# A change to a kernel

A Trainium2 kernel in Tile. Each change is traced through the code before it is run; then its result is given, and at the end why.

## The inputs

From the reference program:

~~~python
D_MODEL = 1024
BATCH = 1
SEQ = 256
DEPTH = 1
MEM_LEN = 256
DA_HEADS = 8
DA_DK = D_MODEL // (2 * DA_HEADS)
DA_DV = 2 * DA_DK
Q_BLOCK = 128
RET_HEADS = 4
RET_DV = D_MODEL // RET_HEADS
RET_DK = RET_DV // 2
RET_CHUNK = 128
MEM_HEADS = 4
MEM_DH = D_MODEL // MEM_HEADS
N_BRANCH = 3
BRANCH_W = D_MODEL
N_GROUPS = 4
EXPERTS_PER_GROUP = 4
N_EXPERTS = N_GROUPS * EXPERTS_PER_GROUP
EXPERT_TOPK = 2
D_FF_EXPERT = D_MODEL // 2
DEEPNORM_ALPHA = (2.0 * DEPTH) ** 0.25
DEEPNORM_BETA = (8.0 * DEPTH) ** -0.25
EPS = 1e-5
SPLIT_SIZES = (DA_HEADS * 2 * DA_DK, DA_HEADS * 2 * DA_DK, DA_HEADS * DA_DV,
               RET_HEADS * RET_DK, RET_HEADS * RET_DK, RET_HEADS * RET_DV, RET_HEADS * RET_DV,
               MEM_HEADS * MEM_DH, N_BRANCH * D_MODEL)
SPLIT_POINTS = tuple(int(v) for v in np.cumsum(SPLIT_SIZES)[:-1])
IN_WIDTH = int(sum(SPLIT_SIZES))
VALUE_SLOTS = (2, 5)
kernel_name = 'hybrid_diffattn_retention_memxattn_hmoe_deepnorm'
~~~

The reference program's inputs, by name, type and shape:

~~~text
x: float32 [1, 256, 1024]
mem: float32 [1, 256, 1024]
w_in: float32 [1, 1024, 10240]
b_gate: float32 [1, 3072]
w_mem_kv: float32 [1, 1024, 2048]
da_lambda: float32 [1, 4, 64]
da_norm_g: float32 [1, 128]
ret_gn_g: float32 [1, 1024]
ret_gn_b: float32 [1, 1024]
w_branch: float32 [1, 3, 1024, 1024]
w_o: float32 [1, 1024, 1024]
ln1_g: float32 [1, 1024]
ln1_b: float32 [1, 1024]
w_rg: float32 [1, 1024, 4]
b_rg: float32 [1, 4]
w_re: float32 [1, 1024, 16]
b_re: float32 [1, 16]
w1: float32 [1, 16, 1024, 512]
w3: float32 [1, 16, 1024, 512]
w2: float32 [1, 16, 512, 1024]
ln2_g: float32 [1, 1024]
ln2_b: float32 [1, 1024]
~~~

## The kernel

This version passes the check below.

~~~python
import math
from contextlib import ExitStack
import concourse.bass as bass
import concourse.tile as tile
from concourse import mybir
from concourse._compat import with_exitstack
from concourse.masks import make_identity
F32 = mybir.dt.float32
F32R = mybir.dt.float32r
I32 = mybir.dt.int32
AF = mybir.ActivationFunctionType
OP = mybir.AluOpType
AX = mybir.AxisListType
PSUM = bass.MemoryType.PSUM
T, D = 256, 1024
KC = D // 128
NT = T // 128
ALPHA = 2.0 ** 0.25
EPS = 1e-5
LAM0 = 0.2
DA_H, RET_H, MEM_H = 8, 4, 4
NE = 16
FF = 512
SLOTS = 64
BIG = 1e30
RAW_BUFS = 5
HL_BUFS = 5
FALLBACK = True
class Weights:
    def __init__(self, nc, pools, blocks):
        self.nc = nc
        self.raw_p, self.hl_p = pools
        self.halves = [h for b in blocks for h in b]
        self.n = 2 * len(self.halves)
        self.raw, self.hl = {}, {}
        self.loaded = 0
        self.ready = 0
    def load(self, upto):
        while self.loaded < min(upto, len(self.halves)):
            t = self.raw_p.tile([128, 4, 512], F32, name="raw")
            src = self.halves[self.loaded]
            dst = t if src.shape[1] == 4 else t.rearrange("p (a b) n -> p a (b n)", a=2)
            self.nc.sync.dma_start(dst, src)
            self.raw[self.loaded] = t
            self.loaded += 1
    def split(self, upto):
        nc = self.nc
        while self.ready < min(upto, self.n):
            j = self.ready
            r = self.raw[j // 2][:, 2 * (j % 2):2 * (j % 2) + 2, :]
            hi = self.hl_p.tile([128, 2, 512], F32R, name="hi")
            lo = self.hl_p.tile([128, 2, 512], F32R, name="lo")
            nc.scalar.copy(hi, r)
            nc.vector.tensor_sub(lo, r, hi)
            self.hl[j] = (hi, lo)
            self.ready += 1
            if j % 2 == 1:
                del self.raw[j // 2]
                self.load(j // 2 + 1 + RAW_BUFS)
def half_views(w):
    v = w.rearrange("(k p) n -> p k n", p=128)
    n = v.shape[1]
    return [v[:, i:i + 4, :] for i in range(0, n, 4)]
@with_exitstack
def tile_block(
    ctx: ExitStack,
    tc: tile.TileContext,
    xT: bass.AP,
    memT: bass.AP,
    x: bass.AP,
    w_in: bass.AP,
    w_mem_kv: bass.AP,
    cols: bass.AP,
    da_lambda: bass.AP,
    w_branch: bass.AP,
    w_o: bass.AP,
    ln: bass.AP,
    w_r: bass.AP,
    b_r: bass.AP,
    w1: bass.AP,
    w3: bass.AP,
    w2: bass.AP,
    out: bass.AP,
):
    nc = tc.nc
    ctx.enter_context(tc.manual_schedule())
    consts = ctx.enter_context(tc.tile_pool(name="consts", bufs=1))
    reg = ctx.enter_context(tc.tile_pool(name="reg", bufs=1))
    raw_p = ctx.enter_context(tc.tile_pool(name="rawp", bufs=RAW_BUFS))
    hl_p = ctx.enter_context(tc.tile_pool(name="hlp", bufs=HL_BUFS))
    work = ctx.enter_context(tc.tile_pool(name="work", bufs=2))
    tags = {"mp": ("wA", 3), "daz": ("wA", 3), "sig": ("wB", 3), "mpT": ("wB", 3), "daT": ("wC", 2), "dao": ("wC", 2),
            "daa": ("wD", 2)}
    def temp(shape, name, dt=F32):
        tag, bufs = tags[name]
        return work.tile(shape, dt, name=name, tag=tag, bufs=bufs)
    small = ctx.enter_context(tc.tile_pool(name="small", bufs=3))
    psum = ctx.enter_context(tc.tile_pool(name="psum", bufs=4, space=PSUM))
    def region(i, shape, dt=F32, name="r"):
        return reg.tile(shape, dt, name=f"{name}_{i}", tag=f"R{i}")
    def bank(tag, shape, bufs=4):
        t = psum.tile([128, 512], F32, name=tag, tag=tag, bufs=bufs)
        if shape is None:
            return t
        a, b = shape
        return t.rearrange("p (a b) -> p a b", a=a)
    win = w_in[0]
    wkv = w_mem_kv[0]
    wbr = w_branch[0]
    def block(w, c0):
        return half_views(w[:, c0:c0 + 512])
    names, blocks = [], []
    def add(kind, g, src, c0):
        names.append((kind, g))
        blocks.append(block(src, c0))
    for i in range(2):
        add("mk", i, wkv, 512 * i)
        add("mq", i, win, 6144 + 512 * i)
        add("mv", i, wkv, 1024 + 512 * i)
    for i in range(2):
        add("dq", i, win, 512 * i)
        add("dk", i, win, 1024 + 512 * i)
        add("dv", i, win, 2048 + 512 * i)
    add("rq", 0, win, 3072)
    add("rk", 0, win, 3584)
    for i in range(2):
        add("rv", i, win, 4096 + 512 * i)
    for n in (2, 0, 1):
        if n == 1:
            for i in range(2):
                add("rg", i, win, 5120 + 512 * i)
        for i in range(2):
            add(f"g{n}", i, win, 7168 + 1024 * n + 512 * i)
        for i in range(2):
            add(f"b{n}", i, wbr[n], 512 * i)
    wo_l = block(w_o[0], 0)
    wo_r = block(w_o[0], 512)
    blocks.append([wo_l[0], wo_r[0]])
    blocks.append([wo_l[1], wo_r[1]])
    n1 = 4 * len(blocks)
    def expert_blocks(e):
        a = half_views(w1[0, e])
        b = half_views(w3[0, e])
        v = w2[0, e].rearrange("(k p) n -> p k n", p=128)
        return a, b, [v[:, 0:2, :], v[:, 2:4, :]]
    ex = [expert_blocks(e) for e in range(NE)]
    blocks.append(ex[0][0])
    for e in range(NE):
        blocks.append(ex[e][1])
        if e + 1 < NE:
            blocks.append(ex[e + 1][0])
        blocks.append(ex[e][2])
    W = Weights(nc, (raw_p, hl_p), blocks)
    cols_t = consts.tile([128, 24 + 8 + 8 + 1], F32, name="cols_t")
    mraw = raw_p.tile([128, KC, T], F32, name="raw")
    nc.sync.dma_start(mraw, memT.rearrange("(k p) t -> p k t", p=128))
    W.load(1)
    xraw = raw_p.tile([128, KC, T], F32, name="raw")
    nc.sync.dma_start(xraw, xT.rearrange("(k p) t -> p k t", p=128))
    W.load(RAW_BUFS - 2)
    nc.scalar.dma_start(cols_t, cols)
    lam_t = temp([128, 4, 64], "daz")
    nc.scalar.dma_start(lam_t, bass.AP(tensor=da_lambda.tensor, offset=da_lambda.offset, ap=[[0, 128], [1, 256]]))
    br_t = consts.tile([128, 20], F32, name="br_t")
    nc.scalar.dma_start(br_t, bass.AP(tensor=b_r.tensor, offset=b_r.offset, ap=[[0, 128], [1, 20]]))
    def split_to(hi, lo, src, step):
        n = src.shape[1]
        for k in range(0, n, step):
            nc.scalar.copy(hi[:, k:k + step], src[:, k:k + step])
            nc.vector.tensor_sub(lo[:, k:k + step], src[:, k:k + step], hi[:, k:k + step])
    mh = region(2, [128, KC, T], F32R, "mh")
    ml = region(3, [128, KC, T], F32R, "ml")
    split_to(mh, ml, mraw, 2)
    xh = region(0, [128, KC, T], F32R, "xh")
    xl = region(1, [128, KC, T], F32R, "xl")
    ident = consts.tile([128, 128], F32, name="ident")
    make_identity(nc, ident)
    fold = consts.tile([128, 64], F32, name="fold")
    nc.gpsimd.tensor_add(fold, ident[:, 0:64], ident[:, 64:128])
    dist = consts.tile([128, 384], F32, name="dist")
    nc.gpsimd.iota(dist[:, 0:256], pattern=[[-1, 256]], base=128, channel_multiplier=1, allow_small_or_imprecise_dtypes=True)
    nc.gpsimd.affine_select(out=dist[:, 0:256], in_=dist[:, 0:256], pattern=[[-1, 256]], compare_op=OP.is_ge,
                            fill=BIG, base=128, channel_multiplier=1)
    nc.gpsimd.tensor_copy(dist[:, 256:384], dist[:, 128:256])
    rel = temp([128, 256], "daa")
    nc.gpsimd.iota(rel, pattern=[[1, 256]], base=0, channel_multiplier=-1, allow_small_or_imprecise_dtypes=True)
    nc.gpsimd.affine_select(out=rel, in_=rel, pattern=[[1, 256]], compare_op=OP.is_ge, fill=1e5, base=0,
                            channel_multiplier=-1)
    decay = consts.tile([128, RET_H, 256], F32, name="decay")
    for h in range(RET_H):
        nc.scalar.activation(decay[:, h, :], rel, AF.Exp, scale=math.log(1.0 - 2.0 ** (-5.0 - h)))
    before = consts.tile([128, 128], F32, name="before")
    nc.gpsimd.memset(before, 1.0)
    nc.gpsimd.affine_select(out=before, in_=before, pattern=[[1, 128]], compare_op=OP.is_gt, fill=0.0, base=0,
                            channel_multiplier=-1)
    ones = consts.tile([128, 128], F32, name="ones")
    nc.gpsimd.memset(ones, 1.0)
    mhalf = consts.tile([128, 2], F32, name="mhalf")
    nc.gpsimd.memset(mhalf, -0.5)
    slot1 = consts.tile([128, SLOTS], F32, name="slot1")
    nc.gpsimd.iota(slot1, pattern=[[1, SLOTS]], base=1, channel_multiplier=0, allow_small_or_imprecise_dtypes=True)
    lprod = temp([128, 2, 64], "daT")
    nc.vector.tensor_mul(lprod, lam_t[:, 0:4:2, :], lam_t[:, 1:4:2, :])
    lsum = small.tile([128, 2], F32, name="lsum", bufs=1)
    nc.vector.reduce_sum(lsum, lprod, axis=AX.X)
    lexp = small.tile([128, 2], F32, name="lexp", bufs=1)
    nc.scalar.activation(lexp, lsum, AF.Exp)
    neglam = consts.tile([128, 1], F32, name="neglam")
    nc.vector.tensor_sub(neglam, lexp[:, 1:2], lexp[:, 0:1])
    nc.vector.tensor_scalar(neglam, neglam, -LAM0, None, op0=OP.add)
    W.split(2)
    split_to(xh, xl, xraw, 2)
    del mraw, xraw
    W.load(RAW_BUFS)
    W.split(HL_BUFS)
    mm = {}
    def stationary(j, first, hi, lo, ah, al, k0):
        if first:
            mm[j // 4] = [bank("mm", (2, 256)) for _ in range(2)]
        for kk in range(2):
            k = k0 + kk
            for c in range(4):
                p = mm[j // 4][c // 2][:, c % 2, :]
                cs = slice(c * 128, c * 128 + 128)
                for i, (w, a) in enumerate(((hi, ah), (hi, al), (lo, ah))):
                    nc.tensor.matmul(p, w[:, kk, cs], a[:, k, :], start=(k == 0 and i == 0 and c % 2 == 0),
                                     stop=(k == KC - 1 and i == 2), skip_group_check=True)
    def moving(j, first, hi, lo, ah, al, k0):
        if first:
            mm[j // 4] = [bank("mm", None) for _ in range(2)]
        for kk in range(2):
            k = k0 + kk
            for t in range(NT):
                p = mm[j // 4][t]
                ts = slice(t * 128, t * 128 + 128)
                for i, (w, a) in enumerate(((hi, ah), (lo, ah), (hi, al))):
                    nc.tensor.matmul(p, a[:, k, ts], w[:, kk, :], start=(k == 0 and i == 0),
                                     stop=(k == KC - 1 and i == 2))
    R = {}
    R["mk"] = region(4, [128, KC, T], name="mk")
    R["mq"] = region(6, [128, KC, T], name="mq")
    R["mv"] = region(5, [128, NT, D], name="mv")
    def copy_out(dst, src, scale, eng):
        if eng == 0:
            nc.scalar.activation(dst, src, AF.Copy, scale=scale)
        elif scale == 1.0:
            nc.vector.tensor_copy(dst, src)
        else:
            nc.vector.tensor_scalar(dst, src, scale, None, op0=OP.mult)
    def evac_T(key, g, banks, scale):
        for i, p in enumerate(banks):
            c = 4 * g + 2 * i
            copy_out(R[key][:, c:c + 2, :], p, scale, i)
    def evac_rows(key, g, banks):
        for t, p in enumerate(banks):
            copy_out(R[key][:, t, 512 * g:512 * g + 512], p, 1.0, t)
    def evac(kind, g, banks):
        if kind in ("mk", "rq", "dk"):
            evac_T(kind, g, banks, 1.0)
        elif kind == "mq":
            evac_T(kind, g, banks, 256.0 ** -0.5)
        elif kind == "dq":
            evac_T(kind, g, banks, 64.0 ** -0.5)
        elif kind == "rk":
            evac_T(kind, g, banks, 128.0 ** -0.5)
        elif kind in ("mv", "dv", "rv"):
            evac_rows(kind, g, banks)
        elif kind == "rg":
            for i, p in enumerate(banks):
                c = 4 * g + 2 * i
                s = temp([128, 2, 256], "sig")
                nc.scalar.activation(s, p, AF.Sigmoid)
                nc.vector.tensor_mul(s, s, p)
                nc.vector.tensor_mul(R["yr"][:, c:c + 2, :], s, R["yr"][:, c:c + 2, :])
        elif kind[0] == "g":
            n = int(kind[1])
            if g == 0:
                R["gate"] = region(2, [128, KC, T], name="gate")
            for i in range(4):
                c = 4 * g + i
                nc.scalar.activation(R["gate"][:, c, :], banks[i // 2][:, i % 2, :], AF.Sigmoid,
                                     bias=cols_t[:, 8 * n + c:8 * n + c + 1])
        elif kind[0] == "b":
            n = int(kind[1])
            for i, p in enumerate(banks):
                c = slice(4 * g + 2 * i, 4 * g + 2 * i + 2)
                if n == 2:
                    nc.vector.tensor_mul(R["merged"][:, c, :], R["gate"][:, c, :], p)
                else:
                    s = temp([128, 2, 256], "sig")
                    nc.vector.tensor_mul(s, R["gate"][:, c, :], p)
                    nc.vector.tensor_add(R["merged"][:, c, :], R["merged"][:, c, :], s)
                if n == 1:
                    nc.scalar.copy(R["oh"][:, c, :], R["merged"][:, c, :])
                    nc.vector.tensor_sub(R["ol"][:, c, :], R["merged"][:, c, :], R["oh"][:, c, :])
    side = {}
    def at(slot, f, *a):
        side.setdefault(slot, []).append((f, a))
    def rsqrt_eps(dst, src, scale=1.0):
        nc.vector.tensor_scalar(dst, src, scale, EPS, op0=OP.mult, op1=OP.add)
        nc.gpsimd.tensor_tensor(dst, dst, mhalf[:, 0:dst.shape[1]], op=OP.pow)
    M = {}
    def mem_scores(h, t):
        if t == 0:
            M[h, "s"] = bank("sd", (2, 256))
        for i in range(2):
            nc.tensor.matmul(M[h, "s"][:, t, :], R["mq"][:, 2 * h + i, t * 128:t * 128 + 128],
                             R["mk"][:, 2 * h + i, :], start=(i == 0), stop=(i == 1))
    def mem_softmax(h):
        s = M.pop((h, "s"))
        st = small.tile([128, 4, 2], F32, name="mst")
        nc.vector.reduce_max(st[:, 0, :], s, axis=AX.X)
        nc.vector.tensor_scalar(st[:, 1, :], st[:, 0, :], -1.0, None, op0=OP.mult)
        p = temp([128, 2, 256], "mp")
        for t in range(NT):
            nc.scalar.activation(p[:, t, :], s[:, t, :], AF.Exp, bias=st[:, 1, t:t + 1], accum_out=st[:, 2, t:t + 1])
        nc.vector.reciprocal(st[:, 3, :], st[:, 2, :])
        for t in range(NT):
            nc.vector.tensor_scalar(p[:, t, :], p[:, t, :], st[:, 3, t:t + 1], None, op0=OP.mult)
        M[h, "p"] = p
    def mem_transpose(h):
        p = M.pop((h, "p"))
        b = bank("sd", (2, 256))
        for m in range(2):
            for t in range(NT):
                nc.tensor.transpose(b[:, m, t * 128:t * 128 + 128], p[:, t, m * 128:m * 128 + 128], ident)
        pT = temp([128, 2, 256], "mpT")
        nc.scalar.copy(pT, b)
        M[h, "pT"] = pT
    def mem_av(h, e):
        if e == 0:
            M[h, "y"] = bank("sd", (2, 256))
        for m in range(2):
            c = 256 * h + 128 * e
            nc.tensor.matmul(M[h, "y"][:, e, :], R["mv"][:, m, c:c + 128], M[h, "pT"][:, m, :],
                             start=(m == 0), stop=(m == 1))
        if e == 1:
            y = M.pop((h, "y"))
            if h == 0:
                R["ym"] = region(7, [128, KC, T], name="ym")
            nc.vector.tensor_copy(R["ym"][:, 2 * h:2 * h + 2, :], y)
    A = {}
    slopes = [2.0 ** (-8.0 * (h + 1.0) / DA_H) for h in range(DA_H)]
    def da_scores(h):
        s = [bank("sd", None) for _ in range(2)]
        for c in range(2):
            ps = slice(64 * c, 64 * c + 64)
            nc.tensor.matmul(s[c][:, 0:256], R["dq"][ps, h, 128:256], R["dk"][ps, h, :], start=True, stop=True)
        for c in range(2):
            ps = slice(64 * c, 64 * c + 64)
            nc.tensor.matmul(s[c][:, 256:384], R["dq"][ps, h, 0:128], R["dk"][ps, h, 0:128], start=True, stop=True)
        z = temp([128, 2, 384], "daz")
        for c in range(2):
            nc.vector.scalar_tensor_tensor(z[:, c, :], dist, -slopes[h], s[c][:, 0:384], op0=OP.mult, op1=OP.add)
        A[h, "z"] = z
    def da_softmax(h):
        z = A[h, "z"]
        st = small.tile([128, 4, 4], F32, name="dst")
        nc.vector.reduce_max(st[:, 0, 0:2], z[:, :, 0:256], axis=AX.X)
        nc.vector.reduce_max(st[:, 0, 2:4], z[:, :, 256:384], axis=AX.X)
        nc.vector.tensor_scalar(st[:, 1, :], st[:, 0, :], -1.0, None, op0=OP.mult)
        for i in range(4):
            ks = slice(0, 256) if i < 2 else slice(256, 384)
            nc.scalar.activation(z[:, i % 2, ks], z[:, i % 2, ks], AF.Exp, bias=st[:, 1, i:i + 1],
                                 accum_out=st[:, 2, i:i + 1])
        A[h, "st"] = st
    def da_combine(h):
        z, st = A.pop((h, "z")), A.pop((h, "st"))
        nc.vector.reciprocal(st[:, 3, :], st[:, 2, :])
        nc.vector.tensor_scalar(st[:, 0, 0:4:2], st[:, 3, 1:4:2], neglam, None, op0=OP.mult)
        a = temp([128, 384], "daa")
        for t, ks in ((0, slice(0, 256)), (1, slice(256, 384))):
            nc.vector.tensor_scalar(a[:, ks], z[:, 1, ks], st[:, 0, 2 * t:2 * t + 1], None, op0=OP.mult)
            nc.vector.scalar_tensor_tensor(a[:, ks], z[:, 0, ks], st[:, 3, 2 * t:2 * t + 1], a[:, ks],
                                           op0=OP.mult, op1=OP.add)
        A[h, "a"] = a
    def da_transpose(h):
        a = A.pop((h, "a"))
        b = bank("sd", None)
        for i in range(3):
            nc.tensor.transpose(b[:, i * 128:i * 128 + 128], a[:, i * 128:i * 128 + 128], ident)
        aT = temp([128, 384], "daT")
        nc.scalar.copy(aT, b[:, 0:384])
        A[h, "aT"] = aT
    def da_av(h):
        aT = A.pop((h, "aT"))
        vs = slice(128 * h, 128 * h + 128)
        b = bank("sd", None)
        nc.tensor.matmul(b[:, 0:128], aT[:, 256:384], R["dv"][:, 0, vs], start=True, stop=True)
        for m in range(2):
            nc.tensor.matmul(b[:, 128:256], aT[:, 128 * m:128 * m + 128], R["dv"][:, m, vs], start=(m == 0),
                             stop=(m == 1))
        st = small.tile([128, 2], F32, name="dss")
        o = temp([128, 2, 128], "dao")
        for t in range(NT):
            nc.scalar.activation(o[:, t, :], b[:, 128 * t:128 * t + 128], AF.Square, accum_out=st[:, t:t + 1])
        rs = small.tile([128, 2], F32, name="drs")
        rsqrt_eps(rs, st, 1.0 / 128)
        for t in range(NT):
            nc.vector.tensor_scalar(o[:, t, :], b[:, 128 * t:128 * t + 128], rs[:, t:t + 1], None, op0=OP.mult)
        A[h, "o"] = o
    def da_out(h):
        o = A.pop((h, "o"))
        b = bank("sd", None)
        for t in range(NT):
            nc.tensor.transpose(b[:, 128 * t:128 * t + 128], o[:, t, :], ident)
        if h == 0:
            R["yd"] = region(6, [128, KC, T], name="yd")
        nc.vector.tensor_scalar(R["yd"][:, h, :], b[:, 0:256], cols_t[:, 40:41], 1.0 - LAM0, op0=OP.mult, op1=OP.mult)
    G = {}
    def ret_scores(h):
        b = bank("sd", None)
        nc.tensor.matmul(b[:, 0:256], R["rk"][:, h, 0:128], R["rq"][:, h, :], start=True, stop=True)
        nc.tensor.matmul(b[:, 256:384], R["rk"][:, h, 128:256], R["rq"][:, h, 128:256], start=True, stop=True)
        s = temp([128, 384], "daa")
        nc.vector.tensor_mul(s[:, 0:256], b[:, 0:256], decay[:, h, :])
        nc.vector.tensor_mul(s[:, 256:384], b[:, 256:384], decay[:, h, 0:128])
        G[h, "s"] = s
    def ret_av(h):
        s = G.pop((h, "s"))
        vs = slice(256 * h, 256 * h + 256)
        b = bank("sd", (2, 256))
        nc.tensor.matmul(b[:, 0, :], s[:, 0:128], R["rv"][:, 0, vs], start=True, stop=True)
        nc.tensor.matmul(b[:, 1, :], s[:, 128:256], R["rv"][:, 0, vs], start=True, stop=False)
        nc.tensor.matmul(b[:, 1, :], s[:, 256:384], R["rv"][:, 1, vs], start=False, stop=True)
        o = temp([128, 2, 256], "mp")
        for t in range(NT):
            bs = small.tile([128, 6], F32, name="bns")
            mv = small.tile([128, 2], F32, name="bnm")
            rs = small.tile([128, 1], F32, name="bnr")
            nc.vector.bn_stats(bs, b[:, t, :])
            nc.vector.bn_aggr(mv, bs)
            rsqrt_eps(rs, mv[:, 1:2])
            nc.vector.tensor_scalar(o[:, t, :], b[:, t, :], mv[:, 0:1], rs, op0=OP.subtract, op1=OP.mult)
        G[h, "o"] = o
    def ret_out(h):
        o = G.pop((h, "o"))
        b = bank("sd", (2, 256))
        for e in range(2):
            for t in range(NT):
                nc.tensor.transpose(b[:, e, t * 128:t * 128 + 128], o[:, t, e * 128:e * 128 + 128], ident)
        if h == 0:
            R["yr"] = region(10, [128, KC, T], name="yr")
        for e in range(2):
            c = 2 * h + e
            nc.scalar.activation(R["yr"][:, c, :], b[:, e, :], AF.Identity, scale=cols_t[:, 24 + c:25 + c],
                                 bias=cols_t[:, 32 + c:33 + c])
    slot = {}
    for gi, (kind, g) in enumerate(names):
        slot[kind, g] = 4 * gi
    def done(kind, g):
        return slot[kind, g] + 4
    for h in range(MEM_H):
        s = done("mv", 0) + 4 * h if h < 2 else done("mv", 1) + 4 * (h - 2)
        at(s, mem_scores, h, 0)
        at(s + 1, mem_scores, h, 1)
        at(s + 1, mem_softmax, h)
        at(s + 4, mem_transpose, h)
        at(s + 6, mem_av, h, 0)
        at(s + 7, mem_av, h, 1)
    for h in range(DA_H):
        s = done("dv", 0) + 3 * h if h < 4 else done("dv", 1) + 3 * (h - 4)
        at(s, da_scores, h)
        at(s + 1, da_softmax, h)
        at(s + 2, da_combine, h)
        at(s + 4, da_transpose, h)
        at(s + 6, da_av, h)
        at(s + 9, da_out, h)
    for h in range(RET_H):
        s = done("rv", 1) + 2 + 3 * h
        at(s, ret_scores, h)
        at(s + 2, ret_av, h)
        at(s + 5, ret_out, h)
    def split_y(key):
        R["fh"] = region(8, [128, KC, T], F32R, name="fh")
        R["fl"] = region(9, [128, KC, T], F32R, name="fl")
        src = R[key]
        for k in range(0, KC, 2):
            nc.scalar.copy(R["fh"][:, k:k + 2, :], src[:, k:k + 2, :])
            nc.vector.tensor_sub(R["fl"][:, k:k + 2, :], src[:, k:k + 2, :], R["fh"][:, k:k + 2, :])
    def start_group(kind, g):
        if g:
            return
        if kind == "dq":
            R["dq"] = region(2, [128, KC, T], name="dq")
            R["dk"] = region(3, [128, KC, T], name="dk")
            R["dv"] = region(8, [128, NT, D], name="dv")
        elif kind == "rq":
            t = region(4, [128, KC, T], name="rqk")
            R["rq"], R["rk"] = t[:, 0:4, :], t[:, 4:8, :]
        elif kind == "rv":
            R["rv"] = region(5, [128, NT, D], name="rv")
        elif kind == "b2":
            R["merged"] = region(3, [128, KC, T], name="merged")
        elif kind == "b1":
            R["oh"] = region(0, [128, KC, T], F32R, "oh")
            R["ol"] = region(1, [128, KC, T], F32R, "ol")
    def pre_group(kind, g):
        if g:
            return
        if kind == "b2":
            split_y("ym")
        elif kind == "b0":
            split_y("yd")
        elif kind == "b1":
            split_y("yr")
    nproj = 4 * len(names)
    for j in range(nproj):
        kind, g = names[j // 4]
        first = j % 4 == 0
        if first:
            start_group(kind, g)
        hi, lo = W.hl[j]
        if kind[0] == "m" and kind != "mq":
            ah, al = mh, ml
        elif kind[0] == "b":
            ah, al = R["fh"], R["fl"]
        else:
            ah, al = xh, xl
        f = moving if kind in ("mv", "dv", "rv") else stationary
        f(j, first, hi, lo, ah, al, 2 * (j % 4))
        del W.hl[j]
        if j % 4 == 3:
            evac(kind, g, mm.pop(j // 4))
        W.split(j + 1 + HL_BUFS)
        for fn, a in side.pop(j, []):
            fn(*a)
        if j % 4 == 2 and j + 2 < nproj:
            pre_group(*names[j // 4 + 1])
    assert not side
    xt = []
    for t in range(NT):
        xt.append(reg.tile([128, D], F32, name=f"xt{t}", tag=f"R7{t}"))
        nc.scalar.dma_start(xt[t], x[0, t * 128:t * 128 + 128, :])
    ln1 = region(4, [128, 2, D], name="ln1")
    nc.scalar.dma_start(ln1, bass.AP(tensor=ln.tensor, offset=ln.offset, ap=[[0, 128], [1, 2 * D]]))
    wr_t = temp([128, KC, 20], "mpT")
    nc.scalar.dma_start(wr_t, w_r.rearrange("(k p) n -> p k n", p=128))
    z = [[bank("mm", None) for _ in range(2)] for _ in range(NT)]
    x1 = region(6, [128, NT, D], name="x1")
    x1h = region(8, [128, NT, D], F32R, "x1h")
    x1l = region(9, [128, NT, D], F32R, "x1l")
    x1T = region(2, [128, KC, T], name="x1T")
    L = small.tile([128, NT, 20], F32, name="L", bufs=1)
    def wo_mm(i, t):
        hi, lo = W.hl[nproj + i]
        hf = (i // 2) % 2
        for kk in range(2):
            k = 4 * (i // 4) + 2 * (i % 2) + kk
            ts = slice(t * 128, t * 128 + 128)
            for n, (w, a) in enumerate(((hi, R["oh"]), (lo, R["oh"]), (hi, R["ol"]))):
                nc.tensor.matmul(z[t][hf], a[:, k, ts], w[:, kk, :], start=(k == 0 and n == 0),
                                 stop=(k == KC - 1 and n == 2))
    def layer_norm(dst, src, gb):
        st = small.tile([128, 2, 6], F32, name="lnst")
        mv = small.tile([128, 2], F32, name="lnmv")
        rs = small.tile([128, 1], F32, name="lnrs")
        for h in range(2):
            nc.vector.bn_stats(st[:, h, :], src[:, 512 * h:512 * h + 512])
        nc.vector.bn_aggr(mv, st)
        rsqrt_eps(rs, mv[:, 1:2])
        for h in range(2):
            hs = slice(512 * h, 512 * h + 512)
            nc.vector.tensor_scalar(src[:, hs], src[:, hs], mv[:, 0:1], rs, op0=OP.subtract, op1=OP.mult)
            nc.vector.tensor_mul(src[:, hs], src[:, hs], gb[:, 0, hs])
            nc.vector.tensor_add(dst[:, hs], src[:, hs], gb[:, 1, hs])
    def ln1_tile(t):
        for h in range(2):
            hs = slice(512 * h, 512 * h + 512)
            nc.vector.scalar_tensor_tensor(xt[t][:, hs], xt[t][:, hs], ALPHA, z[t][h], op0=OP.mult, op1=OP.add)
        layer_norm(x1[:, t, :], xt[t], ln1)
        for h in range(2):
            hs = slice(512 * h, 512 * h + 512)
            nc.scalar.copy(x1h[:, t, hs], x1[:, t, hs])
    def logits_tile(t):
        for h in range(2):
            b = bank("sd", (4, 128))
            for i in range(4):
                k = 4 * h + i
                nc.tensor.transpose(b[:, i, :], x1[:, t, k * 128:k * 128 + 128], ident)
            nc.scalar.copy(x1T[:, 4 * h:4 * h + 4, t * 128:t * 128 + 128], b)
        b = bank("sd", None)
        for k in range(KC):
            nc.tensor.matmul(b[:, 0:20], x1T[:, k, t * 128:t * 128 + 128], wr_t[:, k, :], start=(k == 0),
                             stop=(k == KC - 1))
        nc.vector.tensor_add(L[:, t, :], b[:, 0:20], br_t)
        nc.vector.tensor_sub(x1l[:, t, :], x1[:, t, :], x1h[:, t, :])
    for i in range(4):
        for t in range(NT):
            wo_mm(i, t)
        del W.hl[nproj + i]
        W.split(nproj + i + 1 + HL_BUFS)
    for i in range(4, 8):
        wo_mm(i, 0)
    ln1_tile(0)
    for i in range(4, 8):
        wo_mm(i, 1)
    ln1_tile(1)
    logits_tile(0)
    logits_tile(1)
    for i in range(4, 8):
        del W.hl[nproj + i]
    W.split(nproj + 8 + HL_BUFS)
    n_done = [nproj + 8]
    def st_tile(shape, name):
        return small.tile(shape, F32, name=name, bufs=1)
    rank4 = st_tile([128, 4], "rank4")
    nc.gpsimd.iota(rank4, pattern=[[-1, 4]], base=4, channel_multiplier=0, allow_small_or_imprecise_dtypes=True)
    rank_b = rank4[:, None, :].to_broadcast([128, NT, 4])
    def first_max(v, mx, oh):
        nc.vector.reduce_max(mx, v, axis=AX.X)
        nc.vector.tensor_tensor(oh, v, mx[:, :, None].to_broadcast([128, NT, 4]), op=OP.is_equal)
        nc.vector.tensor_mul(oh, oh, rank_b)
        f = small.tile([128, NT], F32, name="fm")
        nc.vector.reduce_max(f, oh, axis=AX.X)
        nc.vector.tensor_tensor(oh, oh, f[:, :, None].to_broadcast([128, NT, 4]), op=OP.is_equal)
    gmax, goh = st_tile([128, NT], "gmax"), st_tile([128, NT, 4], "goh")
    first_max(L[:, :, 0:4], gmax, goh)
    gex, gsum = st_tile([128, NT, 4], "gex"), st_tile([128, NT], "gsum")
    nc.vector.tensor_sub(gex, L[:, :, 0:4], gmax[:, :, None].to_broadcast([128, NT, 4]))
    nc.scalar.activation(gex, gex, AF.Exp)
    esel = st_tile([128, NT, 4, 4], "esel")
    for t in range(NT):
        nc.vector.tensor_mul(esel[:, t], L[:, t, 4:20].rearrange("p (g e) -> p g e", g=4),
                             goh[:, t, :, None].to_broadcast([128, 4, 4]))
    sel = st_tile([128, NT, 4], "sel")
    nc.vector.reduce_sum(sel, esel.rearrange("p t g e -> p t e g"), axis=AX.X)
    m1, o1 = st_tile([128, NT], "m1"), st_tile([128, NT, 4], "o1")
    first_max(sel, m1, o1)
    sel2 = st_tile([128, NT, 4], "sel2")
    nc.vector.scalar_tensor_tensor(sel2, o1, -BIG, sel, op0=OP.mult, op1=OP.add)
    m2, o2 = st_tile([128, NT], "m2"), st_tile([128, NT, 4], "o2")
    first_max(sel2, m2, o2)
    o12 = st_tile([128, NT, 4], "o12")
    nc.vector.tensor_add(o12, o1, o2)
    Am = st_tile([128, NT, 4, 4], "Am")
    for t in range(NT):
        nc.vector.tensor_mul(Am[:, t], goh[:, t, :, None].to_broadcast([128, 4, 4]),
                             o12[:, t, None, :].to_broadcast([128, 4, 4]))
    Af = Am.rearrange("p t g e -> p t (g e)")
    pb = bank("sd", None)
    nc.tensor.matmul(pb[:, 0:16], before, Af[:, 0, :], start=True, stop=True)
    nc.tensor.matmul(pb[:, 16:32], ones, Af[:, 0, :], start=True, stop=False)
    nc.tensor.matmul(pb[:, 16:32], before, Af[:, 1, :], start=False, stop=True)
    nc.tensor.matmul(pb[:, 32:48], ones, Af[:, 0, :], start=True, stop=False)
    nc.tensor.matmul(pb[:, 32:48], ones, Af[:, 1, :], start=False, stop=True)
    place = consts.tile([128, NT, NE], F32, name="place")
    nc.vector.scalar_tensor_tensor(place, pb[:, 0:32].rearrange("p (t e) -> p t e", t=NT), 1.0, Af, op0=OP.add,
                                   op1=OP.mult)
    counts = consts.tile([128, NE + 1], I32, name="counts")
    cnt_f = st_tile([128, NE + 1], "cnt_f")
    nc.vector.tensor_copy(cnt_f[:, 0:NE], pb[:, 32:48])
    Cw = consts.tile([128, NT, NE], F32, name="Cw")
    def route_weights():
        nc.vector.reduce_max(cnt_f[:, NE:], cnt_f[:, 0:NE], axis=AX.X)
        nc.vector.tensor_copy(counts, cnt_f)
        nc.vector.reduce_sum(gsum, gex, axis=AX.X)
        d12 = st_tile([128, NT], "d12")
        nc.vector.tensor_sub(d12, m2, m1)
        nc.scalar.activation(d12, d12, AF.Exp)
        den = st_tile([128, NT], "den")
        nc.vector.scalar_tensor_tensor(den, d12, 1.0, gsum, op0=OP.add, op1=OP.mult)
        c1 = st_tile([128, NT], "c1")
        nc.vector.reciprocal(c1, den)
        c2 = st_tile([128, NT], "c2")
        nc.vector.tensor_mul(c2, c1, d12)
        for t in range(NT):
            nc.vector.tensor_scalar(o12[:, t], o1[:, t], c1[:, t:t + 1], None, op0=OP.mult)
            nc.vector.scalar_tensor_tensor(o12[:, t], o2[:, t], c2[:, t:t + 1], o12[:, t], op0=OP.mult, op1=OP.add)
            nc.vector.tensor_mul(Cw[:, t].rearrange("p (g e) -> p g e", g=4),
                                 goh[:, t, :, None].to_broadcast([128, 4, 4]),
                                 o12[:, t, None, :].to_broadcast([128, 4, 4]))
    B = {}
    sel_t = region(3, [128, 2, NT, 4, 2, SLOTS], F32R, "sel")
    def batch_select(key, entries):
        s = sel_t[:, key % 2]
        if entries[0][0] != entries[1][0]:
            e0 = entries[0][0]
            for t in range(NT):
                nc.vector.tensor_tensor(s[:, t, :, 0, :], slot1[:, None, :].to_broadcast([128, 4, SLOTS]),
                                        place[:, t, e0:e0 + 4, None].to_broadcast([128, 4, SLOTS]), op=OP.is_equal)
        else:
            for i, (e, base) in enumerate(entries):
                q = small.tile([128, NT], F32, name="plc")
                nc.vector.tensor_scalar(q, place[:, :, e], -float(base), None, op0=OP.add)
                nc.vector.tensor_tensor(s[:, :, i, 0, :], slot1[:, None, :].to_broadcast([128, NT, SLOTS]),
                                        q[:, :, None].to_broadcast([128, NT, SLOTS]), op=OP.is_equal)
        B[key, "S"] = s
    def batch_gather(key, i):
        if i == 0:
            a, b = (0, 1) if key % 2 == 0 and key < 4 else (4, 5)
            B[key, "xg"] = [region(r, [128, 4, 4, 2, SLOTS], F32R, "xg") for r in (a, b)]
        k0, part = 2 * (i // 2), i % 2
        src = x1l if part else x1h
        s = B[key, "S"]
        b = bank("sd", (2, 256))
        for kk in range(2):
            k = k0 + kk
            for t in range(NT):
                nc.tensor.matmul(b[:, kk, :], src[:, t, k * 128:k * 128 + 128], s[:, t, :, 0, :], start=(t == 0),
                                 stop=(t == 1))
        dst = B[key, "xg"][k0 // 4][:, k0 % 4:k0 % 4 + 2, :, part, :]
        v = b.rearrange("p k (e s) -> p k e s", e=4)
        if i % 2:
            nc.vector.tensor_copy(dst, v)
        else:
            nc.scalar.copy(dst, v)
    def batch_back(key, i, e):
        if i == 0:
            B[key, "ST"] = reg.tile([128, 4, T], F32R, name="ST", tag=f"R7{key % 2}")
            for t in range(NT):
                nc.gpsimd.tensor_copy(B[key, "S"][:, t, :, 1, :], B[key, "S"][:, t, :, 0, :])
        s = B[key, "S"].bitcast(F32).rearrange("p t e a s -> p t e (a s)")
        b = bank("sd", None)
        for t in range(NT):
            nc.tensor.transpose(b[:, t * 128:t * 128 + 128], s[:, t, i, :], ident)
        for t in range(NT):
            nc.tensor.matmul(b[:, 256:257], s[:, t, i, :], Cw[:, t, e:e + 1], start=(t == 0), stop=(t == 1))
        nc.scalar.copy(B[key, "ST"][:, i, :], b[:, 0:256])
        c = small.tile([128, 1], F32, name="cslot", bufs=8)
        nc.vector.tensor_copy(c, b[:, 256:257])
        B[key, "c", i] = c
    acc = []
    started = [False]
    E = {}
    def up(wq, j0, key, i, name, extra=None):
        p = bank("sd", None)
        for q in range(4):
            hi, lo = wq.hl[j0 + q]
            for kk in range(2):
                k = 2 * q + kk
                a = B[key, "xg"][k // 4][:, k % 4, i].rearrange("p a s -> p (a s)")
                for n, w in enumerate((hi, lo)):
                    nc.tensor.matmul(p, a, w[:, kk, :], start=(k == 0 and n == 0), stop=(k == KC - 1 and n == 1))
            del wq.hl[j0 + q]
            wq.split(j0 + q + 1 + HL_BUFS)
            if extra:
                extra(q)
        r = temp([128, 512], name)
        if name == "mp":
            nc.scalar.copy(r, p)
        else:
            nc.vector.tensor_copy(r, p)
        return r
    def fold_T(p, r, n):
        for f in range(4):
            nc.tensor.matmul(p[:, n, f * SLOTS:f * SLOTS + SLOTS], r[:, f * 128:f * 128 + 128], fold, start=True,
                             stop=True)
    def act_h(p):
        sh = temp([128, 256], "dao")
        nc.scalar.activation(sh, p[:, 0, :], AF.Silu)
        hm = temp([128, 4, SLOTS], "daa")
        nc.vector.tensor_mul(hm, sh.rearrange("p (f s) -> p f s", f=4), p[:, 1, :].rearrange("p (f s) -> p f s", f=4))
        hh = temp([128, 4, 2, SLOTS], "sig", F32R)
        nc.scalar.copy(hh[:, :, 0, :], hm)
        nc.vector.tensor_sub(hh[:, :, 1, :], hm, hh[:, :, 0, :])
        return hh
    def down(wq, j0, hh, c, extra=None):
        p = [bank("sd", None) for _ in range(2)]
        for q in range(4):
            hi, lo = wq.hl[j0 + q]
            for h in range(2):
                for n, w in enumerate((hi, lo)):
                    nc.tensor.matmul(p[h], hh[:, q].rearrange("p a s -> p (a s)"), w[:, h, :],
                                     start=(q == 0 and n == 0), stop=(q == 3 and n == 1))
            del wq.hl[j0 + q]
            wq.split(j0 + q + 1 + HL_BUFS)
            if extra:
                extra(q)
        y = reg.tile([128, 2, D], F32R, name="y", tag=("R2", "R10")[E.setdefault("ny", 0) % 2])
        E["ny"] += 1
        for h in range(2):
            hs = slice(512 * h, 512 * h + 512)
            nc.scalar.activation(y[:, 0, hs], p[h], AF.Copy, scale=c)
            nc.vector.scalar_tensor_tensor(y[:, 1, hs], p[h], c, y[:, 0, hs], op0=OP.mult, op1=OP.subtract)
        return y
    def scatter(y, st):
        if not acc:
            acc.extend([[bank("mm", None) for _ in range(2)] for _ in range(NT)])
        first = not started[0]
        started[0] = True
        for t in range(NT):
            for h in range(2):
                for n in range(2):
                    nc.tensor.matmul(acc[t][h], st[:, t * 128:t * 128 + 128], y[:, n, 512 * h:512 * h + 512],
                                     start=(first and n == 0), stop=True, skip_group_check=True)
    def prep(b):
        es = [(4 * b + i, 0) for i in range(4)]
        q = [lambda: batch_select(b, es)]
        for i in range(8):
            q.append(lambda i=i: batch_gather(b, i))
        for i in range(4):
            q.append(lambda i=i: batch_back(b, i, 4 * b + i))
        return q
    todo = prep(0)
    for f in todo[:9]:
        f()
    route_weights()
    todo = todo[9:]
    def piece(_):
        if todo:
            todo.pop(0)()
    j = n_done[0]
    h1 = up(W, j, 0, 0, "mp", piece)
    j += 4
    y_prev = None
    for e in range(NE):
        if e % 4 == 2 and e < 12:
            todo.extend(prep(e // 4 + 1))
        h3 = up(W, j, e // 4, e % 4, "mpT", piece)
        j += 4
        pT = bank("sd", (2, 256))
        fold_T(pT, h1, 0)
        if y_prev is not None:
            scatter(*y_prev)
        fold_T(pT, h3, 1)
        hh = act_h(pT)
        if e + 1 < NE:
            h1 = up(W, j, (e + 1) // 4, (e + 1) % 4, "mp", piece)
            j += 4
        if e == 12:
            ln2 = region(0, [128, 2, D], name="ln2")
            nc.scalar.dma_start(ln2, bass.AP(tensor=ln.tensor, offset=ln.offset + 2 * D, ap=[[0, 128], [1, 2 * D]]))
        y = down(W, j, hh, B[e // 4, "c", e % 4], piece)
        j += 4
        y_prev = (y, B[e // 4, "ST"][:, e % 4, :])
    scatter(*y_prev)
    assert j == W.n and not todo
    if FALLBACK:
        most = nc.values_load(counts[0:1, NE:NE + 1], min_val=0, max_val=T)
        with tc.If(most > SLOTS, preferred_fallthrough_block=False):
            for e in range(NE):
                cnt = nc.values_load(counts[0:1, e:e + 1], min_val=0, max_val=T)
                with tc.If(cnt > SLOTS, preferred_fallthrough_block=False):
                    key = 4 + e
                    batch_select(key, [(e, SLOTS * i) for i in range(4)])
                    for i in range(8):
                        batch_gather(key, i)
                    for i in range(4):
                        batch_back(key, i, e)
                    for i in range(1, 4):
                        a, b3, c2 = ex[e]
                        wq = Weights(nc, (raw_p, hl_p), [a, b3, c2])
                        wq.load(RAW_BUFS)
                        wq.split(HL_BUFS)
                        r1 = up(wq, 0, key, i, "mp")
                        r3 = up(wq, 4, key, i, "mpT")
                        pT = bank("sd", (2, 256))
                        fold_T(pT, r1, 0)
                        fold_T(pT, r3, 1)
                        y = down(wq, 8, act_h(pT), B[key, "c", i])
                        scatter(y, B[key, "ST"][:, i, :])
    for t in range(NT):
        f = reg.tile([128, D], F32, name=f"f{t}", tag=f"R7{t}")
        for h in range(2):
            hs = slice(512 * h, 512 * h + 512)
            nc.vector.scalar_tensor_tensor(f[:, hs], x1[:, t, hs], ALPHA, acc[t][h], op0=OP.mult, op1=OP.add)
        layer_norm(f, f, ln2)
        nc.sync.dma_start(out[0, t * 128:t * 128 + 128, :], f)
def kernel(**inputs):
    import numpy as np
    import concourse.bacc as bacc
    from concourse.bass_utils import run_bass_kernel_spmd
    v = {k: np.asarray(a) for k, a in inputs.items()}
    x, mem = v["x"][0], v["mem"][0]
    cols = np.concatenate([v["b_gate"][0].reshape(24, 128), v["ret_gn_g"][0].reshape(8, 128),
                           v["ret_gn_b"][0].reshape(8, 128), v["da_norm_g"][0].reshape(1, 128)], axis=0).T
    ln = np.concatenate([v["ln1_g"], v["ln1_b"], v["ln2_g"], v["ln2_b"]], axis=0)
    w_r = np.concatenate([v["w_rg"][0], v["w_re"][0]], axis=1)
    b_r = np.concatenate([v["b_rg"], v["b_re"]], axis=1)
    feeds = dict(xT=x.T, memT=mem.T, x=v["x"], w_in=v["w_in"], w_mem_kv=v["w_mem_kv"], cols=cols,
                 da_lambda=v["da_lambda"], w_branch=v["w_branch"], w_o=v["w_o"], ln=ln, w_r=w_r, b_r=b_r,
                 w1=v["w1"], w3=v["w3"], w2=v["w2"])
    nc = bacc.Bacc("TRN2", target_bir_lowering=False, num_devices=1)
    arrays, args = {}, []
    for name, a in feeds.items():
        a = np.ascontiguousarray(a)
        arrays[f"in_{name}_dram"] = a
        args.append(nc.dram_tensor(f"in_{name}_dram", a.shape, mybir.dt.from_np(a.dtype), kind="ExternalInput").ap())
    args.append(nc.dram_tensor("out_0_dram", (1, T, D), F32, kind="ExternalOutput").ap())
    with tile.TileContext(nc) as tc:
        tile_block(tc, *args)
    r = run_bass_kernel_spmd(nc, [arrays], core_ids=[0])
    return r.results[0]["out_0_dram"]
~~~

## The check

Each version is built for the chip and then run in the instruction-level simulator with its race detector on. The run must end, and the outputs must be finite and agree with the reference within bounds. A version can fail by a data race, a semaphore race, a deadlock, NaN or inf, wrong values, a read of memory that it has not written, or a refusal by the build. The simulator fills memory that was never written with NaN and refuses most reads of bytes that still belong to an earlier tile. Tile gives a tile its slot at its first write; tiles of one tag take their slots in the order in which the code first writes them, while other ready work may be reordered; a deadlock over slots is found when the kernel is built.

## Change 1, to the kernel above

~~~diff
--- before.py
+++ after.py
@@ -7,6 +7,7 @@
 from concourse.masks import make_identity
 F32 = mybir.dt.float32
 F32R = mybir.dt.float32r
+BF16 = mybir.dt.bfloat16
 I32 = mybir.dt.int32
 AF = mybir.ActivationFunctionType
 OP = mybir.AluOpType
@@ -25,6 +26,7 @@
 BIG = 1e30
 RAW_BUFS = 5
 HL_BUFS = 5
+AHEAD = 5
 FALLBACK = True
 class Weights:
     def __init__(self, nc, pools, blocks):
@@ -189,11 +191,11 @@
     decay = consts.tile([128, RET_H, 256], F32, name="decay")
     for h in range(RET_H):
         nc.scalar.activation(decay[:, h, :], rel, AF.Exp, scale=math.log(1.0 - 2.0 ** (-5.0 - h)))
-    before = consts.tile([128, 128], F32, name="before")
+    before = consts.tile([128, 128], BF16, name="before")
     nc.gpsimd.memset(before, 1.0)
     nc.gpsimd.affine_select(out=before, in_=before, pattern=[[1, 128]], compare_op=OP.is_gt, fill=0.0, base=0,
                             channel_multiplier=-1)
-    ones = consts.tile([128, 128], F32, name="ones")
+    ones = consts.tile([128, 128], BF16, name="ones")
     nc.gpsimd.memset(ones, 1.0)
     mhalf = consts.tile([128, 2], F32, name="mhalf")
     nc.gpsimd.memset(mhalf, -0.5)
@@ -561,30 +563,31 @@
         rsqrt_eps(rs, mv[:, 1:2])
         for h in range(2):
             hs = slice(512 * h, 512 * h + 512)
-            nc.vector.tensor_scalar(src[:, hs], src[:, hs], mv[:, 0:1], rs, op0=OP.subtract, op1=OP.mult)
-            nc.vector.tensor_mul(src[:, hs], src[:, hs], gb[:, 0, hs])
-            nc.vector.tensor_add(dst[:, hs], src[:, hs], gb[:, 1, hs])
+            nc.vector.scalar_tensor_tensor(src[:, hs], src[:, hs], mv[:, 0:1], gb[:, 0, hs], op0=OP.subtract,
+                                           op1=OP.mult)
+            nc.vector.scalar_tensor_tensor(dst[:, hs], src[:, hs], rs, gb[:, 1, hs], op0=OP.mult, op1=OP.add)
     def ln1_tile(t):
         for h in range(2):
             hs = slice(512 * h, 512 * h + 512)
             nc.vector.scalar_tensor_tensor(xt[t][:, hs], xt[t][:, hs], ALPHA, z[t][h], op0=OP.mult, op1=OP.add)
         layer_norm(x1[:, t, :], xt[t], ln1)
+    def logits_tile(t):
+        lb = bank("sd", None)
         for h in range(2):
             hs = slice(512 * h, 512 * h + 512)
-            nc.scalar.copy(x1h[:, t, hs], x1[:, t, hs])
-    def logits_tile(t):
-        for h in range(2):
             b = bank("sd", (4, 128))
             for i in range(4):
                 k = 4 * h + i
                 nc.tensor.transpose(b[:, i, :], x1[:, t, k * 128:k * 128 + 128], ident)
             nc.scalar.copy(x1T[:, 4 * h:4 * h + 4, t * 128:t * 128 + 128], b)
-        b = bank("sd", None)
-        for k in range(KC):
-            nc.tensor.matmul(b[:, 0:20], x1T[:, k, t * 128:t * 128 + 128], wr_t[:, k, :], start=(k == 0),
-                             stop=(k == KC - 1))
-        nc.vector.tensor_add(L[:, t, :], b[:, 0:20], br_t)
-        nc.vector.tensor_sub(x1l[:, t, :], x1[:, t, :], x1h[:, t, :])
+            for k in range(4 * h, 4 * h + 4):
+                nc.tensor.matmul(lb[:, 0:20], x1T[:, k, t * 128:t * 128 + 128], wr_t[:, k, :], start=(k == 0),
+                                 stop=(k == KC - 1))
+        for h in range(2):
+            hs = slice(512 * h, 512 * h + 512)
+            nc.scalar.copy(x1h[:, t, hs], x1[:, t, hs])
+            nc.vector.tensor_sub(x1l[:, t, hs], x1[:, t, hs], x1h[:, t, hs])
+        return lb
     for i in range(4):
         for t in range(NT):
             wo_mm(i, t)
@@ -595,12 +598,14 @@
     ln1_tile(0)
     for i in range(4, 8):
         wo_mm(i, 1)
-    ln1_tile(1)
-    logits_tile(0)
-    logits_tile(1)
     for i in range(4, 8):
         del W.hl[nproj + i]
-    W.split(nproj + 8 + HL_BUFS)
+    lb = [None, None]
+    lb[0] = logits_tile(0)
+    ln1_tile(1)
+    lb[1] = logits_tile(1)
+    for t in range(NT):
+        nc.vector.tensor_add(L[:, t, :], lb[t][:, 0:20], br_t)
     n_done = [nproj + 8]
     def st_tile(shape, name):
         return small.tile(shape, F32, name=name, bufs=1)
@@ -633,7 +638,7 @@
     first_max(sel2, m2, o2)
     o12 = st_tile([128, NT, 4], "o12")
     nc.vector.tensor_add(o12, o1, o2)
-    Am = st_tile([128, NT, 4, 4], "Am")
+    Am = small.tile([128, NT, 4, 4], BF16, name="Am", bufs=1)
     for t in range(NT):
         nc.vector.tensor_mul(Am[:, t], goh[:, t, :, None].to_broadcast([128, 4, 4]),
                              o12[:, t, None, :].to_broadcast([128, 4, 4]))
@@ -733,14 +738,15 @@
                 for n, w in enumerate((hi, lo)):
                     nc.tensor.matmul(p, a, w[:, kk, :], start=(k == 0 and n == 0), stop=(k == KC - 1 and n == 1))
             del wq.hl[j0 + q]
-            wq.split(j0 + q + 1 + HL_BUFS)
-            if extra:
-                extra(q)
+            if q < 3:
+                if extra:
+                    extra(q)
+                wq.split(j0 + q + 1 + AHEAD)
         r = temp([128, 512], name)
-        if name == "mp":
-            nc.scalar.copy(r, p)
-        else:
-            nc.vector.tensor_copy(r, p)
+        nc.scalar.copy(r, p)
+        wq.split(j0 + 4 + AHEAD)
+        if extra:
+            extra(3)
         return r
     def fold_T(p, r, n):
         for f in range(4):
@@ -764,15 +770,19 @@
                     nc.tensor.matmul(p[h], hh[:, q].rearrange("p a s -> p (a s)"), w[:, h, :],
                                      start=(q == 0 and n == 0), stop=(q == 3 and n == 1))
             del wq.hl[j0 + q]
-            wq.split(j0 + q + 1 + HL_BUFS)
-            if extra:
-                extra(q)
+            if q < 3:
+                wq.split(j0 + q + 1 + AHEAD)
+                if extra:
+                    extra(q)
         y = reg.tile([128, 2, D], F32R, name="y", tag=("R2", "R10")[E.setdefault("ny", 0) % 2])
         E["ny"] += 1
         for h in range(2):
             hs = slice(512 * h, 512 * h + 512)
             nc.scalar.activation(y[:, 0, hs], p[h], AF.Copy, scale=c)
             nc.vector.scalar_tensor_tensor(y[:, 1, hs], p[h], c, y[:, 0, hs], op0=OP.mult, op1=OP.subtract)
+        wq.split(j0 + 4 + AHEAD)
+        if extra:
+            extra(3)
         return y
     def scatter(y, st):
         if not acc:
@@ -793,12 +803,17 @@
             q.append(lambda i=i: batch_back(b, i, 4 * b + i))
         return q
     todo = prep(0)
-    for f in todo[:9]:
+    for f in todo[:5]:
         f()
-    route_weights()
+    W.split(n_done[0] + HL_BUFS)
+    first = todo[5:9]
     todo = todo[9:]
     def piece(_):
-        if todo:
+        if first:
+            first.pop(0)()
+            if not first:
+                route_weights()
+        elif todo:
             todo.pop(0)()
     j = n_done[0]
     h1 = up(W, j, 0, 0, "mp", piece)
~~~

### Trace

1. Hunks in order.
- `BF16` and `AHEAD = 5` are added.
- `before` and `ones` become bf16.
- `layer_norm` uses two `scalar_tensor_tensor` ops per half.
- `logits_tile` allocates `lb` (tag "sd") first, interleaves the logit matmuls with the transposes, takes over the `x1h` copy, and returns `lb`.
- The order becomes `logits_tile(0)`, `ln1_tile(1)`, `logits_tile(1)`, then the adds into `L`. `W.split(nproj + 8 + HL_BUFS)` is removed here.
- `Am` becomes bf16.
- `up`: for q<3 `extra` runs before `split`; q=3's split and `extra(3)` follow the evacuation, now always on ScalarE.
- `down`: q=3's split and `extra(3)` follow the writes of `y`.
- `todo[:5]` runs up front, `W.split` moves after it, and `todo[5:9]` plus `route_weights` run as pieces inside the first `up`.

2. `layer_norm`. The first op gives (src − mean)·g, the second gives that·rs + b, the same value up to rounding. Operands are two SBUF tensors and one fp32 pointer scalar, all from partition 0. For `layer_norm(f, f, ln2)`, half h=1 reads only its own columns, and `bn_aggr` precedes both halves, so the aliasing is sound.

3. bf16 operands. `before`, `ones` and `Am` hold only 0 and 1, exact in bf16. All five matmuls into `pb` have both operands bf16 and an fp32 PSUM output; sums reach at most 256. `nc.gpsimd.memset` and `affine_select` write SBUF only. `place` is computed from `pb[:, 0:32]` (one PSUM input) and `Af` (bf16 SBUF), output fp32. `Cw` is built from `goh` and `o12`, which stay fp32, so routing weights keep their precision.

4. Accumulation in `lb`. k=0 has `start=True`; k=1..3 follow; then the h=1 transposes write another "sd" tile; then k=4..7 add. The Trainium skill, "PSUM — Partial Sum Buffer", states that a first matmul clears the written-bits only of the bank holding its output. Each "sd" tile is `[128, 512]` fp32, a whole bank, so the transposes leave `lb`'s bits set. `x1T[:, k]` for k in 4h..4h+3 is written by the `nc.scalar.copy` just above the matmuls.

5. "sd" slots (4) across the logits. First writes: b(0,h0), lb0, b(0,h1), b(1,h0), lb1, b(1,h1). lb0 and lb1 stay live until the `L` adds. lb1 is the fifth and needs b(0,h0) released, done by its ScalarE copy. b(1,h1) can take b(0,h1)'s slot. Does anything wait on the late VectorE `L` add? At most lb0, lb1 and two transients are live, so no slot request depends on it. `x1[:, 1]` is written by `ln1_tile(1)` before `logits_tile(1)` in code order; `x1l` follows its `x1h` copy per half.

6. The weight index. `names` has 6+6+2+2+14 = 30 groups, so nproj = 120. After `i=3` of the W_o loop, `W.split(129)` leaves pieces 124..128 split, five `hi` slots. Pieces 124..127 are read by `wo_mm(4..7, t)` and then free. The moved `W.split(128 + 5)` makes 129..132 before `up` starts at j=128. In `up`, q=0 deletes 128 and splits to 134, q=2 to 136, the tail to `j0 + 4 + AHEAD` = 137. These are the old targets, since AHEAD equals HL_BUFS. `down` starting at any j0 finds j0..j0+4 ready. The fallback `wq` has n = 12 and `split` clamps with `min(upto, self.n)`.

7. The gathers moved into `up`. `prep(0)` is [select, gather 0..7, back 0..3]. `todo[:5]` is select and gathers 0..3; `first` is gathers 4..7. In `batch_gather`, `k0, part = 2 * (i // 2), i % 2`:
- i=0,1: k 0,1, hi and lo
- i=2,3: k 2,3
- i=4,5: k 4,5
- i=6,7: k 6,7

`up` step q reads `xg[k // 4][:, k % 4, i]` for k = 2q, 2q+1, as "p (a s)", both parts.

8. First `up(W, 128, 0, 0, "mp", piece)` by hand.
- q=0 reads k 0,1 (gathers 0,1 done). `extra(0)` runs gather 4: k 4,5 hi.
- q=1 reads k 2,3 (gathers 2,3 done). `extra(1)` runs gather 5: k 4,5 lo.
- q=2 reads k 4,5, both parts written. `extra(2)` runs gather 6: k0=6, part 0, writing `xg[1][:, 2:4, :, 0, :]`.
- q=3 reads k 6,7: `xg[1][:, 2, 0]` and `xg[1][:, 3, 0]`, 128 columns each, part 0 and part 1.

Who writes part 1 for k 6,7? Only gather 7, `dst = xg[1][:, 2:4, :, 1, :]`. It is the last entry of `first` and is popped by `extra(3)`. In the new `up`, `if q < 3` skips it in the loop, and `extra(3)` stands after `nc.scalar.copy(r, p)`. Even in the old position it would come after the q=3 matmuls. So the matmul for k=6 reads columns 64..127 of its stationary operand before their writer is traced.

9. What those bytes hold. For key 0, `a, b = (0, 1)`, so `xg[1]` is `region(1, ...)`, tag "R1", one slot of 8 KiB per partition. Earlier tenants are `xl` and then `R["ol"]`, `[128, 8, 256]`, fully written. `xg[1]` takes the slot at gather 4's write. Element offsets: k%4=2, expert 0, part 1 is 2·512 + 64 = 1088..1151, bytes 4352..4607, last written as `ol`. Tile sees a read followed by a later write, so it orders gather 7's copy after the matmul; this is no race. The read is of bytes still belonging to `ol`, on every schedule, and the simulator refuses such a read.

10. Remaining pieces, briefly. `route_weights` runs in `extra(3)` after gather 7, and `batch_back` 0..3 run in the h3 `up` of e=0, after `Cw` is written; `down` for e=0 finds `B[0, "c", 0]`. For batch 1, queued at e=2: 13 pieces over h3(2), h1(3), down(2) and the first of h3(3); gather 7 is piece 9, in down(2), before h1(4) in trip e=3. Back 0 is piece 10, well before `down` of e=4. Batch 3, queued at e=10, empties at e=11, so `not todo` holds.

11. "sd" slots inside the first `up`: `p` is live with one gather bank at a time, each released by its own copy, which depends on no later instruction. The splits' `hi` slot needs the matmuls of piece j0+q, already issued before. No cycle appears. SBUF use shrinks slightly with the bf16 tiles.

12. Weighing. Steps 2 to 6, 10 and 11 show no build refusal or slot deadlock. Steps 8 and 9 show a certain fault: the q=3 matmuls of the first `up` read the lo half of k 6,7 in `xg[1]` before gather 7 writes it, in a slot still holding `ol`. Were the read allowed, expert 0's `h1` would take stale finite values, but the refusal comes earlier. The forecast is a failure by a read of another tile's bytes.

Verdict before the run: it reads memory that it has not written, or goes out of bounds (chance of passing: 3 in 100).

### Result

The version read memory that it had not written, or went out of bounds.

~~~text
RuntimeError: Attempt to read data for sbuf tensor xg_1_4481 (id: 528) accessed memory that's potentially conflicting with
  - ol_1_3953 (line 102, id: 455)
~~~

## Trying a fix

Steps 8 and 9 found this fault: the xg tile named in the message is `xg[1]` on tag "R1", and the conflicting ol_1 is its former tenant. A repair must place gather 7 before q=3; starting the pieces one gather later does so and keeps `up` unchanged.

~~~diff
--- before.py
+++ after.py
@@ -804,8 +804,8 @@
         return q
     todo = prep(0)
-    for f in todo[:5]:
+    for f in todo[:6]:
         f()
     W.split(n_done[0] + HL_BUFS)
-    first = todo[5:9]
+    first = todo[6:9]
     todo = todo[9:]
     def piece(_):
~~~

Gather 4 now precedes `up`; gathers 5, 6 and 7 run at q=0, 1 and 2, so q=2 and q=3 find both parts of their k written. `route_weights` follows gather 7 and writes `Cw` before `extra(3)` runs back 0. That back needs one "sd" bank after `p` is copied out, and the slot of the dead `xt[0]`. The remaining risk is a fault in the untried bf16 or `lb` code. Chance of passing: 90 in 100.

The patched version passed the check.

The passing run confirms that the first `up` no longer reads unwritten bytes, and that `route_weights` in `extra(2)` and back 0 in `extra(3)` are sound in the simulator; it was not run on a chip. The patch cures the fault. It gives up tracing gather 4 inside `up`. Calling `extra(q)` ahead of each step's matmuls is another place, untried. No hunk was tested alone.

## Why change 1 failed

The deciding rule is the checker's, shown by the message: it refuses most reads of bytes that still belong to an earlier tile, this matmul's among them. The order comes from the code. Before the change, `todo[:9]` traced all eight gathers ahead of `up`.

By the code, a chip would be harmed too: expert 0's `h1` would use `ol`'s residuals in place of `x1l`'s for k 6,7. Whether that error exceeds the bounds is not run.

The trace in hindsight. Step 8 decided it, by running the first `up` by hand, and step 9 named the earlier tenant of the slot. The failing result also shows that the build accepted the bf16 operands and found no slot deadlock, as steps 3, 5 and 11 expected. The patched version's pass agrees with the arithmetic of steps 2, 4 and 6 and with step 10's order for the later batches; for batch 0 it moves `route_weights` to `extra(2)` and back 0 to `extra(3)`. Step 9's order of gather 7's copy after the matmul rests on Tile's dependency tracking, and the reported failure is consistent with it. Step 12's stale finite values are not run.

To carry over. When producer steps are moved into callbacks inside the loop that consumes them, list trip by trip which slices each trip reads and which callback has been traced before it. Include every part (hi and lo) of the last trip.
